# A change to a kernel

A Trainium2 kernel in raw Bass. Each change is traced through the code before it is run; then its result is given, and at the end why.

## The inputs

From the reference program:

~~~python
D_MODEL = 1024
BATCH = 1
SEQ = 1024
DEPTH = 2
DEC_BATCH = 8
DEC_SEQ = 8
PAST_LEN = 8192
PAGE_SIZE = 128
N_MIXERS = 2
N_RET_LAYERS = (DEPTH + 1) // 2
N_SSM_LAYERS = DEPTH // 2
RET_HEADS = 4
RET_DK = D_MODEL // RET_HEADS
RET_DV = 2 * RET_DK
RET_VW = RET_HEADS * RET_DV
RET_IN = 2 * RET_HEADS * RET_DK + 2 * RET_VW
SSM_DINNER = 2 * D_MODEL
SSM_HEADDIM = 64
SSM_HEADS = SSM_DINNER // SSM_HEADDIM
SSM_GROUPS = 8
SSM_DSTATE = 128
SSM_CONV = 4
SSM_CONVDIM = SSM_DINNER + 2 * SSM_GROUPS * SSM_DSTATE
SSM_IN = 2 * SSM_DINNER + 2 * SSM_GROUPS * SSM_DSTATE + SSM_HEADS
CHUNK = 128
ROPE_BASE = 10000.0
EPS = 1e-6
kernel_name = "retnet_mamba2_interleaved_decode_step"
_drawn_inputs = setup_inputs
def setup_inputs(seed: int = 0) -> dict:
    key = jax.random.key(seed)
    ks = jax.random.split(key, 24)
    nr, ns = N_RET_LAYERS, N_SSM_LAYERS
    f32 = jnp.float32
    dt0 = jnp.exp(jax.random.uniform(ks[17], (ns, SSM_HEADS), f32) * (math.log(0.1) - math.log(0.001)) + math.log(0.001))
    return {
        "x_prompt": jax.random.normal(ks[0], (BATCH, SEQ, D_MODEL), f32),
        "x_sample": jax.random.normal(ks[1], (DEC_BATCH, DEC_SEQ, D_MODEL), f32),
        "state_ret": 0.1 * jax.random.normal(ks[2], (nr, DEC_BATCH, RET_HEADS, RET_DK, RET_DV), f32),
        "state_ssm": 0.1 * jax.random.normal(ks[3], (ns, DEC_BATCH, SSM_HEADS, SSM_DSTATE, SSM_HEADDIM), f32),
        "state_conv": jax.random.normal(ks[4], (ns, DEC_BATCH, SSM_CONV - 1, SSM_CONVDIM), f32),
        "ret_norm": 1.0 + 0.02 * jax.random.normal(ks[5], (nr, D_MODEL), f32),
        "ret_w_in": jax.random.normal(ks[6], (nr, D_MODEL, RET_IN), f32) * D_MODEL ** -0.5,
        "ret_head_norm": 1.0 + 0.02 * jax.random.normal(ks[7], (nr, RET_VW), f32),
        "ret_w_out": jax.random.normal(ks[8], (nr, RET_VW, D_MODEL), f32) * RET_VW ** -0.5,
        "ssm_norm": 1.0 + 0.02 * jax.random.normal(ks[9], (ns, D_MODEL), f32),
        "ssm_w_in": jax.random.normal(ks[10], (ns, D_MODEL, SSM_IN), f32) * D_MODEL ** -0.5,
        "ssm_conv_w": jax.random.normal(ks[11], (ns, SSM_CONV, SSM_CONVDIM), f32) * SSM_CONV ** -0.5,
        "ssm_conv_b": 0.01 * jax.random.normal(ks[12], (ns, SSM_CONVDIM), f32),
        "ssm_dt_bias": dt0 + jnp.log(-jnp.expm1(-dt0)),
        "ssm_a_log": jnp.log(jax.random.uniform(ks[13], (ns, SSM_HEADS), f32, 1.0, 16.0)),
        "ssm_d": 1.0 + 0.02 * jax.random.normal(ks[14], (ns, SSM_HEADS), f32),
        "ssm_gate_norm": 1.0 + 0.02 * jax.random.normal(ks[15], (ns, SSM_DINNER), f32),
        "ssm_w_out": jax.random.normal(ks[16], (ns, SSM_DINNER, D_MODEL), f32) * SSM_DINNER ** -0.5,
        "final_norm": 1.0 + 0.02 * jax.random.normal(ks[18], (D_MODEL,), f32),
    }
def setup_inputs(seed=0):
    import zlib
    import numpy as np
    out = dict(_drawn_inputs(seed))
    spreads = {}
    factors = {'ret_head_norm': 3.385,
     'ssm_conv_b': 3.686,
     'ssm_d': 7.986,
     'ssm_gate_norm': 4.233,
     'final_norm': 2.895}
    for name, (base, spread) in spreads.items():
        noise = np.random.default_rng([zlib.crc32(name.encode()), seed]).standard_normal(out[name].shape)
        drawn = base * np.exp(spread * noise) if base else spread * noise
        out[name] = __import__('jax').numpy.asarray(drawn.astype(out[name].dtype))
    for name, factor in factors.items():
        out[name] = (out[name] * factor).astype(out[name].dtype)
    return out
~~~

## The kernel

This version passes the check below. Parts that the changes do not touch are left out, as marked.

~~~python
import numpy as np
import concourse.bass as bass
from concourse import mybir
from contextlib import ExitStack
F32 = mybir.dt.float32
F32R = mybir.dt.float32r
ALU = mybir.AluOpType
ACT = mybir.ActivationFunctionType
P = 128
D = 1024
SEQ = 1024
DB, DS = 8, 8
NS = DB * DS
T = SEQ + NS
KD = D // P
BLK = 4
TB = T // BLK
BANK = 512
NCH = SEQ // P
RH, RDK, RDV = 4, 256, 512
RIN = 2 * RH * RDK + 2 * RH * RDV
INNER = 2 * D
KI = INNER // P
SG, SHG, SDS, SHD = 8, 4, 128, 64
SHEADS = SG * SHG
# ... lines 26 to 34 left out
def shape_constants():
    half = RDK // 2
# ... lines 37 to 72 left out
    }
def dma_wait(eng, sem, n):
    eng.wait_ge(sem, 16 * n)
def held(eng, sem, value, passed):
    eng.wait_ge(sem, value)
    eng.sem_inc(passed, 1)
def phase_heads(nc, sb, ps, sem, A, out):
    PAIRS, KH, HT = RIN // P // 2, KD // 2, T // 2
# ... lines 81 to 94 stand in the diff
    with ExitStack() as ctx:
        xh = sb(ctx, "x1hi", [P, 7, KH, HT], F32R)
        with ExitStack() as c:
            xr = sb(c, "x1raw", [P, 7, KH, HT], F32)
        xl = sb(ctx, "x1lo", [P, 7, KH, HT], F32R)
# ... lines 100 to 123 stand in the diff
        (ident_in, gain_in, eps_in, squared, log, root, normed, turned, x_raw, x_hi, x22, s1_raw, s3_raw, s2_raw, s4_raw, s_hi,
# ... lines 125 to 130 stand in the diff
            sem("y1_" + n) for n in ("mm", "s1", "c11", "u2", "u3", "u4", "c22", "c21", "c12", "crossed", "roped", "tanhed", "gated"))
        stored = [sem("y1_stored0"), sem("y1_stored1")]
        def offs(t):
            return slice(TILES[t][1], TILES[t][1] + TILES[t][2])
        def by_k(t):
            w = TILES[t][2]
            return turn_ps[t % TP][:, 0:KD * w].rearrange("p (a k t) -> p a k t", a=2, k=KH)
        def slot(i):
            return bank[:, 2 * i:2 * i + 2, 0:HB]
        def quarter(s, tile, half):
            return C[s][:, tile, half * HT:(half + 1) * HT].rearrange("p (i t) -> p i t", i=2)
        def half_of(x, half):
            return x[:, half * HT:(half + 1) * HT]
        def over_pairs(eng, pair):
# ... lines 145 to 154 stand in the diff
                            pair(w, s, kind, kind, False, False)
        with nc.Block() as block:
            @block.sync
            def _(sp):
                def load_x(t):
                    h, at, w = TILES[t]
                    a, b = h * HT + at, h * HT + at + w
                    if t >= XB:
                        sp.wait_ge(turned, t - XB + 1)
                    if a < SEQ:
                        sp.dma_start(xin[0:min(b, SEQ) - a, t % XB, :], A["x_prompt"][0, a:min(b, SEQ), :]).then_inc(x_in[t], 16)
                    if b > SEQ:
                        n = max(a, SEQ)
                        sp.dma_start(xin[n - a:b - a, t % XB, :], sample[n - SEQ:b - SEQ, :]).then_inc(x_in[t], 16)
# ... lines 169 to 171 left out
                def store(u, v, s, kind):
                    for j in range(2):
# ... lines 174 to 178 left out
                        if kind == "gate":
                            sp.wait_ge(gated, 4 * u - 4 * kinds.index("gate") + 3 + j)
                        sp.dma_start(out[bass.ds((2 * u + j) * P, P), :], C[s][:, j, :]).then_inc(stored[s], 16)
                def pair(v, s, kind, prev, first, last):
                    u = 2 * v + s
                    if not first:
                        store(u - 1, v - 1 + s, 1 - s, prev)
                    if not isinstance(v, int) or u + 2 < PAIRS:
                        sp.wait_ge(raw_done, u + 2)
                        load_raw(u + 2)
# ... lines 189 to 202 stand in the diff
                store(PAIRS - 1, PAIRS // 2 - 1, 1, "gate")
                for s in range(2):
                    dma_wait(sp, stored[s], PAIRS)
            @block.tensor
            def _(pe):
                def part(s, idx, i, at):
                    for k in range(KH):
                        for j, (w, x) in enumerate(((wh, xh), (wh, xl), (wl, xh))):
                            last = nc.tensor.matmul(bank[:, 2 * at + i, 0:HB], w[s][:, idx, k, :],
                                                    x[:, idx, k, i * HB:(i + 1) * HB],
                                                    start=(k == 0 and j == 0), stop=(k == KH - 1 and j == 2))
                    if i == 1:
                        last.then_inc(mm, 1)
                def weights(u, idx):
                    pe.wait_ge(w_low, 7 * u + SPLIT.index(idx) + 1)
# ... lines 218 to 272 stand in the diff
                            pe.wait_ge(u2_done, u + 1)
                        if idx == S4:
                            pe.wait_ge(c11, u + 1)
                        for i in range(2):
                            part(s, idx, i, SLOT[idx])
                over_pairs(pe, pair)
            @block.scalar
            def _(act):
                def high(u, s, idxs):
                    for idx in idxs:
                        if idx in ADDED:
                            act.wait_ge(added, 4 * u + ADDED[idx])
                            src = wr[s][:, idx, :, :]
                        else:
# ... lines 287 to 294 stand in the diff
                    m = ms[0:w, t:t + 1]
                    nc.scalar.activation(junk[0:w, 0:D], xin[0:w, t % XB, :], ACT.Square, accum_out=m).then_inc(squared, 1)
                    act.wait_ge(squared, t + 1)
                    nc.scalar.activation(m, m, ACT.Ln, bias=eps[0:w, 0:1], scale=1.0 / D).then_inc(log, 1)
                    act.wait_ge(log, t + 1)
# ... lines 300 to 317 stand in the diff
                def tanh(u, s, n, tile, half, there):
                    Q = 4 * u - 4 * kinds.index("gate") + n
                    act.wait_ge(there, u + 1)
                    if not isinstance(u, int) or Q > 1:
                        act.wait_ge(gated, Q - 1)
# ... lines 323 to 370 stand in the diff
                    dve.wait_ge(raw_in, 32 * u + 32)
                    b11, b21, b12, b22 = raw[:, 0, 0:KH, :], raw[:, 0, KH:KD, :], raw[:, 1, 0:KH, :], raw[:, 1, KH:KD, :]
                    t1, t2, t3, t4 = (wr[s][:, idx, :, :] for idx in (T1, T2, T3, T4))
                    nc.vector.tensor_tensor(t1, b12, b11, ALU.subtract).then_inc(added, 1)
                    nc.vector.tensor_tensor(t3, b22, b12, ALU.subtract).then_inc(added, 1)
                    dve.wait_ge(added, 4 * u + 1)
                    nc.vector.tensor_tensor(t2, b22, t1, ALU.subtract).then_inc(added, 1)
                    dve.wait_ge(added, 4 * u + 3)
                    nc.vector.tensor_tensor(t4, b21, t2, ALU.subtract).then_inc(added, 1)
                def low(u, s, idxs):
                    for idx in idxs:
# ... lines 382 to 384 left out
                        if idx == T2:
                            dve.wait_ge(added, 4 * u + 4)
                        src = wr[s][:, idx, :, :] if idx in ADDED else \
                            raw[:, 1 if idx == B22 else 0, slice(0, KH) if idx == B11 else slice(KH, KD), :]
                        nc.vector.tensor_tensor(wl[s][:, idx, :, :], src, wh[s][:, idx, :, :], ALU.subtract).then_inc(w_low, 1)
                        if idx == B22:
                            dve.wait_ge(w_low, 7 * u + SPLIT.index(idx) + 1)
                            dve.sem_inc(raw_done, 1)
                def norm(t):
                    w = TILES[t][2]
# ... lines 395 to 437 stand in the diff
                    nc.vector.tensor_tensor(quarter(s, 0, 0), slot(2), s1, ALU.add).then_inc(c11, 1)
                def take_u3(u, at=4, place=3):
                    ready(u, at)
                    dve.wait_ge(u2_done, u + 1)
# ... lines 442 to 455 stand in the diff
                def take_c12(u, s, place=2):
                    ready(u, 7)
                    dve.wait_ge(u4_done, u + 1)
                    nc.vector.tensor_tensor(quarter(s, 1, 0), slot(place), u2, ALU.add).then_inc(c12, 1)
                def rope(u, s, half):
                    n = 2 * u + (0 if half else 1)
                    if not isinstance(u, int) or n:
                        dve.wait_ge(roped, n)
# ... lines 464 to 475 left out
                    nc.vector.tensor_tensor(b, prod[:, 1, :], b, ALU.add).then_inc(roped, 1)
                def gate(u, s, n, tile, half):
                    dve.wait_ge(tanhed, 4 * u - 4 * kinds.index("gate") + n + 1)
                    x = half_of(C[s][:, tile, :], half)
                    nc.vector.scalar_tensor_tensor(x, prod[:, n % 2, :], 1.0, x, ALU.add, ALU.mult).then_inc(gated, 1)
                def finish_last(u, s, kind, place=2):
                    take_c12(u, s, place)
                    if kind == "rope":
# ... lines 484 to 509 stand in the diff
                    if not last:
                        low(u + 1, 1 - s, SPLIT[0:3])
                    take_c11(u, v, s)
                    if not last:
                        low(u + 1, 1 - s, SPLIT[3:5])
                    take_u3(u)
                    if not last:
                        low(u + 1, 1 - s, SPLIT[5:7])
                    if kind == "gate":
                        gate(u, s, 0, 0, 0)
                    take_c22(u, s)
                    take_u4(u)
                    if kind == "gate":
                        gate(u, s, 1, 1, 1)
                    take_c21(u, s)
                    if kind == "rope":
                        rope(u, s, 1)
                    if kind == "gate":
# ... lines 528 to 547 stand in the diff
    NV = RDV // P
    NK = RDK // P
    with ExitStack() as ctx:
        SL = 4
        qk = sb(ctx, "r_qk", [P, SL, 2 * NK, P], F32)
        vg = sb(ctx, "r_vg", [P, SL, 2 * NV, P], F32)
        qs, gs = sb(ctx, "r_qs", [P, NK, NS], F32), sb(ctx, "r_gs", [P, NV, NS], F32)
        kks, vvs = sb(ctx, "r_kks", [P, NK, 2, NS], F32), sb(ctx, "r_vvs", [P, NV, 2, NS], F32)
        S = sb(ctx, "r_S", [P, NK, RDV], F32)
# ... lines 557 to 603 left out
        def slot(c):
            return 2 if c == NCH else c % 2
        def taken(h, c):
            return 16 * (h if c == NCH else (NCH // 2) * h + c // 2) + B
        with nc.Block() as block:
# ... lines 609 to 683 left out
            def _(pe):
# ... lines 685 to 687 left out
                def turn(n, sums, kT_in, vT_in):
                    held(pe, q["v_ev"], n + B, passed)
                    for k in range(NV):
                        last = nc.tensor.transpose(v_ps[:, k * P:(k + 1) * P], vT_in(k), ident[:, :])
                    last.then_inc(q["v_t"], 1)
                    held(pe, q["k_ev"], n + B, passed)
                    held(pe, q["sc_ev"], n + B, passed)
                    held(pe, q["ss_ev"], sums + B, passed)
                    for k in range(NK):
                        last = nc.tensor.transpose(k_ps[:, k * P:(k + 1) * P], kT_in(k), ident[:, :])
                    last.then_inc(q["k_t"], 1)
# ... lines 699 to 715 left out
                def sample(h, c):
# ... lines 717 to 720 left out
                    for k in ks:
                        at = (k * DB + c) * NS
# ... lines 723 to 732 left out
                def group(h, first=False, more=True):
                    for c in range(NCH):
# ... lines 735 to 749 left out
                        if c or not first:
                            turned = prep(h1, c1) + 1 if following else 9 * RH
# ... lines 752 to 782 left out
                    turned = prep(h + 1, 0) + 1 if more else 9 * RH
# ... lines 784 to 974 left out
def phase_ssd(nc, sb, ps, sem, A, O, room, xn_dram, params, rows_dram, dtail, lnb, etot, etot_s, g_dram, ss_dram, weights, stale):
    W = SHG * SHD
# ... lines 977 to 980 left out
    H, NT = SHEADS, NCH + 1
# ... lines 982 to 985 left out
    with ExitStack() as ctx:
        SL = 4
        DH = 2
        hi, lo, raw, whi, wlo, mid, th, zb_even = room
# ... lines 990 to 1029 left out
        bank = ps(ctx, "s_ps", [P, 6, BANK])
# ... lines 1031 to 1039 left out
        x_high, x_low, c_in, c_turned, c_taken, d_loaded, d_high, d_low, mm, step, clamped, tr, trd, sums, rows_out = (
# ... lines 1041 to 1057 left out
        def slot(c):
            return 2 if c == NCH else c % 2
        def taken(g, c):
            return 16 * (g if c == NCH else (NCH // 2) * g + c // 2) + B
        def padded(x, h):
            at = h * 3 * SHD - (h % 2) * SHD
# ... lines 1064 to 1086 left out
        with nc.Block() as block:
            @block.sync
            def _(sp):
# ... lines 1090 to 1142 left out
                def load_x(b):
                    sp.dma_start(xraw[b], xn_dram.rearrange("(k p) t -> p k t", p=P)[:, :, b * TB:(b + 1) * TB]
                                 ).then_inc(x_in[b], 16)
# ... lines 1146 to 1202 left out
            def _(pe):
                for n in names:
                    pe.sem_inc(q[n], B)
                def unit(G, S, order=None):
# ... lines 1207 to 1219 left out
                def turn(g, c, par):
                    n, r = prep(g, c), width(c)
                    held(pe, q["tok"], n + B, passed)
                    nc.tensor.transpose(t_ps[0:r, 0:P], zb[par][:, 0, cols(c)], ident[:, :])
                    for k in range(NX):
                        last = nc.tensor.transpose(t_ps[0:r, P + k * P:2 * P + k * P], zb[par][:, XS + k, cols(c)], ident[:, :])
                    last.then_inc(q["turned"], 1)
# ... lines 1227 to 1380 left out
            def _(act):
# ... lines 1382 to 1483 left out
                def group(g, par, first=False, more=True, beyond=True):
                    for c in range(NCH):
# ... lines 1486 to 1516 left out
                        if not more:
# ... lines 1518 to 1525 left out
                            at = slice(c * BANK, (c + 1) * BANK)
# ... lines 1527 to 1578 left out
                for i in range(EARLY):
                    S = early_unit(i)
# ... lines 1581 to 1731 left out
            def _(dve):
# ... lines 1733 to 1795 left out
                        nc.vector.tensor_tensor(yc[:, :, 0:r], crossed[:, :, 0:r], by[:, :, 0:r], ALU.mult).then_inc(q["part"], 1)
# ... lines 1797 to 1814 left out
                def group(g, par, more=True, beyond=True):
                    for c in range(NCH):
# ... lines 1817 to 1823 left out
                        add = st_ps[:, 0:W].rearrange("p (h n) -> p h n", h=SHG)
# ... lines 1825 to 1851 left out
                def block_low(b):
                    for i in range(2):
                        dve.wait_ge(x_high, 2 * b + i + 1)
                        v = (slice(None), slice(i * KD // 2, (i + 1) * KD // 2))
                        at = v + (slice(b * TB, (b + 1) * TB),)
# ... lines 1857 to 1935 left out
def split_weights(nc, sem, tag, w, gain, hn, raw, whi, wlo):
# ... lines 1937 to 1942 left out
    def high(act, k):
        if k == 0:
            dma_wait(act, hn_in, 1)
        dma_wait(act, w_in[k], 1)
        nc.scalar.activation(whi[:, k, :], raw[:, k, :], ACT.Copy, scale=hn[:, k:k + 1]).then_inc(high_done, 1)
    def low(dve, k):
        if k == 0:
            dma_wait(dve, hn_in, 1)
        dve.wait_ge(high_done, k + 1)
        nc.vector.scalar_tensor_tensor(wlo[:, k, :], raw[:, k, :], hn[:, k:k + 1], whi[:, k, :],
                                       ALU.mult, ALU.subtract).then_inc(low_done, 1)
    parts = Weights()
    parts.load_gain, parts.load, parts.high, parts.low = load_gain, load, high, low
    return parts
def phase_mix(nc, sb, ps, sem, tag, A, whi, wlo, NG, scale, g_dram, ss_dram, resid, gain, stale, h_dram=None,
              turned_dram=None, y=None):
    NT, PARTS, KP = NCH + 1, 4, KI // 4
# ... lines 1960 to 1963 left out
    with ExitStack() as ctx:
# ... lines 1965 to 1970 left out
        gB = sb(ctx, tag + "gB", [P, D], F32)
# ... lines 1972 to 1978 left out
        consts, ready, g_log, g_root, scaled, hi_done, lo_done, mm, added, squared, log, root, normed, turned, xT_done = (
            sem(tag + n) for n in ("consts", "ready", "g_log", "g_root", "scaled", "hi_done", "lo_done", "mm", "added",
                                   "squared", "log", "root", "normed", "turned", "xT_done"))
        def part(t, i):
            return PARTS * t + i + 1
# ... lines 1984 to 1987 left out
        with nc.Block() as block:
# ... lines 1989 to 2041 left out
            def _(pe):
# ... lines 2043 to 2049 left out
                def turn(t):
# ... lines 2051 to 2074 left out
            def _(act):
# ... lines 2076 to 2083 left out
                def high(t, i):
                    act.wait_ge(scaled, part(t, i))
                    if t >= 2 and i == 0:
                        act.wait_ge(mm, t - 1)
                    v = (slice(None), t % 2, ks(i), slice(0, rows[t]))
                    nc.scalar.activation(ghi[v], gr[v], ACT.Copy).then_inc(hi_done, 1)
# ... lines 2090 to 2121 left out
            def _(dve):
# ... lines 2123 to 2129 left out
                def low(t, i):
                    dve.wait_ge(hi_done, part(t, i))
                    v = (slice(None), t % 2, ks(i), slice(0, rows[t]))
                    nc.vector.tensor_tensor(glo[v], gr[v], ghi[v], ALU.subtract).then_inc(lo_done, 1)
# ... lines 2134 to 2161 left out
def program(nc, A, O):
    with ExitStack() as top:
        def sb(ctx, name, shape, dt):
            return ctx.enter_context(nc.sbuf_tensor(name, shape, dt))
# ... lines 2166 to 2168 left out
        def sem(name):
            in_use.append(nc.alloc_semaphore(name=name))
            return in_use[-1]
# ... lines 2172 to 2187 left out
        with ExitStack() as c:
            whi = sb(c, "w2hi", [P, KI, D], F32R)
            with ExitStack() as c1:
                raw = sb(c1, "w2raw", [P, KI, D], F32)
# ... lines 2192 to 2229 left out
def kernel(**inputs):
# ... lines 2231 to 2234 left out
    A = {n: nc.dram_tensor(f"in_{n}", arrays[f"in_{n}"].shape, F32, kind="ExternalInput").ap() for n in _INS}
    for n, a in shape_constants().items():
        arrays[f"const_{n}"] = a
        A[n] = nc.dram_tensor(f"const_{n}", a.shape, F32, kind="ExternalInput").ap()
# ... lines 2239 to 2242 left out
~~~

## The check

Each version is built for the chip and then run in the instruction-level simulator with its race detector on. The run must end, and the outputs must be finite and agree with the reference within bounds. A version can fail by a data race, a semaphore race, a deadlock, NaN or inf, wrong values, a read of memory that it has not written, or a refusal by the build. The simulator fills memory that was never written with NaN and refuses most reads of bytes that still belong to an earlier tile.

## Change 1, to the kernel above

~~~diff
--- before.py
+++ after.py
@@ -81,14 +81,15 @@
     HB = HT // 2
     TILES = [(h, P * j, min(P, HT - P * j)) for h in range(2) for j in range((HT + P - 1) // P)]
     NT, NH = len(TILES), len(TILES) // 2
-    XB, TP = 4, 3
+    XB, TP = 3, 3
     ORDER = (0, 1, 2, 3, 4, 5, 6)
-    ORDER_0 = (0, 2, 5, 1, 4, 3, 6)
+    ORDER_1 = (0, 2, 5, 3, 1, 4, 6)
     A11, S2, A12, S3, S1, A22, S4 = range(7)
+    A21 = S4
     B11, T2, B21, T3, T1, T4, B22 = range(7)
     SPLIT = (B11, B21, B22, T3, T1, T2, T4)
     ADDED = {T1: 1, T3: 2, T2: 3, T4: 4}
-    SLOT, SLOT_0 = (0, 1, 2, 3, 0, 1, 2), (0, 1, 2, 2, 0, 3, 1)
+    SLOT, SLOT_1 = (0, 1, 2, 3, 0, 1, 2), (0, 0, 2, 1, 2, 3, 1)
     kinds = ["rope"] * (RH * RDK // P) + ["copy"] * (INNER // P // 2) + ["gate"] * (INNER // P // 2)
     w_v = A["ret_w_in"][0, :, :].rearrange("(k p) n -> p k n", p=P)
     sample = A["x_sample"].rearrange("b s d -> (b s) d")
@@ -100,24 +101,26 @@
         raw = sb(ctx, "w1raw", [P, 2, KD, P], F32)
         sums = sb(ctx, "y1sums", [P, 3, 2, HB], F32)
         s1, u2, u3 = sums[:, 0, :, :], sums[:, 1, :, :], sums[:, 2, :, :]
-        cos, sin = sb(ctx, "y1cos", [P, T], F32), sb(ctx, "y1sin", [P, T], F32)
-        junk = cos
+        junk = sums.rearrange("p a i t -> p (a i t)")
         ident = sb(ctx, "x1ident", [P, P], F32)
         ms, eps = sb(ctx, "x1ms", [P, NT], F32), sb(ctx, "x1eps", [P, 1], F32)
+        with ExitStack() as c:
+            sb(c, "room_w1", [P, 4, KH, P], F32)
+            xin = sb(c, "x1in", [P, XB, D], F32)
         wh, wl, wr, C = [], [], [], []
         for s in range(2):
-            if s == 1:
-                with ExitStack() as c:
-                    xin = sb(c, "x1in", [P, XB, D], F32)
-                    gB = sb(c, "x1gain", [P, D], F32)
-                    rawA = sb(c, "x1first", [P, 2, KH, HT], F32)
             wh.append(sb(ctx, f"w1hi{s}", [P, 7, KH, P], F32R))
             with ExitStack() as c:
                 wr.append(sb(c, f"w1sum{s}", [P, 7, KH, P], F32))
             wl.append(sb(ctx, f"w1lo{s}", [P, 7, KH, P], F32R))
             if s == 1:
+                with ExitStack() as c:
+                    gB = sb(c, "x1gain", [P, D], F32)
+                    rawA = sb(c, "x1first", [P, 2, KH, HT], F32)
+                cos, sin = sb(ctx, "y1cos", [P, T], F32), sb(ctx, "y1sin", [P, T], F32)
                 prod = sb(ctx, "y1prod", [P, 2, HT], F32)
             C.append(sb(ctx, f"y1out{s}", [P, 2, T], F32))
+        first_hi, first_lo = wh[0][:, 0:4, :, :], wl[0][:, 3:7, :, :]
         bank = ps(ctx, "p1ps", [P, 8, BANK])
         turn_ps = [bank[:, 2 + 2 * i:4 + 2 * i, :].rearrange("p a n -> p (a n)") for i in range(TP)]
         x_in = [sem(f"x1_in{t}") for t in range(NT)]
@@ -125,6 +128,7 @@
          xa, xs1, xs3, xs2, xs4, s4_hi) = (sem("x1_" + n) for n in (
              "ident_in", "gain_in", "eps_in", "squared", "log", "root", "normed", "turned", "raw", "hi", "22", "s1_raw", "s3_raw",
              "s2_raw", "s4_raw", "s_hi", "a", "s1", "s3", "s2", "s4", "s4_hi"))
+        units, taken, raw_first = sem("y1_units"), sem("y1_taken"), sem("x1_raw_first")
         raw_in, raw_done, added, w_high, w_low, tables_in = (
             sem("w1_" + n) for n in ("raw_in", "raw_done", "added", "high", "low", "tables_in"))
         mm, s1_done, c11, u2_done, u3_done, u4_done, c22, c21, c12, crossed, roped, tanhed, gated = (
@@ -145,10 +149,10 @@
             for v in range(PAIRS // 2):
                 u = 2 * v
                 kind, prev = kinds[u], kinds[u - 1] if v else None
-                if v == 0 or v == PAIRS // 2 - 1 or kind != prev:
+                if v < 2 or v == PAIRS // 2 - 1 or kind != prev:
                     for s in range(2):
                         pair(v, s, kind, prev if s == 0 else kind, u + s == 0, u + s == PAIRS - 1)
-                elif kinds[u - 2] != kind or v == 1 or kinds[u - 3] != kind:
+                elif v == 2 or kinds[u - 3] != kind:
                     end = next(e for e in range(v, PAIRS // 2) if e == PAIRS // 2 - 1 or kinds[2 * e] != kind)
                     with eng.Fori(v, end) as w:
                         for s in range(2):
@@ -189,14 +193,14 @@
                 sp.dma_start(ident[:, :], A["ident"]).then_inc(ident_in, 16)
                 load_x(0)
                 sp.dma_start(gB[:, :], A["ret_norm"][0, :].unsqueeze(0).to_broadcast([P, D])).then_inc(gain_in, 16)
-                for t in range(1, XB):
-                    load_x(t)
+                load_x(1)
+                load_x(2)
                 load_raw(0)
                 for t in range(XB, NT):
                     load_x(t)
                 sp.wait_ge(raw_done, 1)
                 load_raw(1)
-                sp.wait_ge(squared, NT)
+                sp.wait_ge(s1_raw, 2)
                 sp.dma_start(cos[:, :], A["cos"]).then_inc(tables_in, 16)
                 sp.dma_start(sin[:, :], A["sin"]).then_inc(tables_in, 16)
                 over_pairs(sp, pair)
@@ -218,55 +222,82 @@
                 def turn(t):
                     w = TILES[t][2]
                     if t >= TP:
-                        pe.wait_ge(*((x_hi, t - TP + 1) if t - TP < NH else (x22, t - TP - NH + 1)))
+                        pe.wait_ge(*((xa, t - TP + 1) if t - TP < NH else (s2_raw, t - TP - NH + 1)))
                     pe.wait_ge(normed, t + 1)
                     for k in range(KD):
                         last = nc.tensor.transpose(turn_ps[t % TP][:, k * w:(k + 1) * w], xin[0:w, t % XB, k * P:(k + 1) * P],
                                                    ident[0:w, 0:w])
                     last.then_inc(turned, 1)
+                def unit(b, j):
+                    n, h, i = 2 * b + j, b // 2, b % 2
+                    pe.wait_ge(w_low, j + 1)
+                    pe.wait_ge(x22 if h else xa, NH if i else HB // P + 1)
+                    if n >= 2:
+                        pe.wait_ge(taken, n - 1)
+                    for kk in range(KD):
+                        half, k = kk // KH, kk % KH
+                        idx = (A21, A22)[half] if h else (A11, A12)[half]
+                        for p, (w, x) in enumerate(((first_hi, xh), (first_hi, xl), (first_lo, xh))):
+                            last = nc.tensor.matmul(bank[:, n % 2, 0:HB], w[:, 2 * j + half, k, :],
+                                                    x[:, idx, k, i * HB:(i + 1) * HB],
+                                                    start=(kk == 0 and p == 0), stop=(kk == KD - 1 and p == 2))
+                    last.then_inc(units, 1)
                 def first_pair():
-                    operand = {A11: xa, A12: xa, A22: x22, S1: xs1, S2: xs2, S3: xs3, S4: xs4}
-                    def product(idx, i):
-                        weights(0, idx)
-                        pe.wait_ge(operand[idx], NH if i else HB // P + 1)
-                        if idx == A12:
-                            pe.wait_ge(x22, 3)
-                        if idx == A22:
-                            pe.wait_ge(x22, 4)
+                    dma_wait(pe, ident_in, 1)
+                    for t in range(4):
+                        turn(t)
+                    unit(0, 0)
+                    turn(4)
+                    unit(0, 1)
+                    turn(5)
+                    turn(6)
+                    unit(1, 0)
+                    turn(7)
+                    unit(1, 1)
+                    turn(8)
+                    turn(9)
+                    for b in range(2, 4):
+                        for j in range(2):
+                            unit(b, j)
+                    pe.wait_ge(units, 8)
+                    pe.sem_inc(mm, 7)
+                def second_pair():
+                    operand = {S1: xs1, S2: xs2, S3: xs3, S4: xs4}
+                    for idx in ORDER_1:
+                        weights(1, idx)
+                        if idx == A11:
+                            pe.wait_ge(taken, 8)
+                            pe.wait_ge(s2_raw, NT - NH)
                         if idx == S2:
-                            pe.wait_ge(x22, 5)
+                            pe.wait_ge(s1_done, 2)
                         if idx == S1:
-                            pe.wait_ge(s1_done, 1)
-                        if idx == S3:
-                            pe.wait_ge(c11, 1)
+                            pe.wait_ge(c11, 2)
                         if idx == S4:
-                            pe.wait_ge(u2_done, 1)
-                        part(0, idx, i, SLOT_0[idx])
-                    dma_wait(pe, ident_in, 1)
-                    between = {5: 0, 6: 1}
-                    for t in range(NT):
-                        turn(t)
-                        if t in between:
-                            product(A11, between[t])
-                    for idx in ORDER_0[1:]:
+                            pe.wait_ge(u3_done, 2)
                         for i in range(2):
-                            product(idx, i)
+                            if idx in operand:
+                                pe.wait_ge(operand[idx], i + 1)
+                            part(1, idx, i, SLOT_1[idx])
                 def pair(v, s, kind, prev, first, last):
                     u = 2 * v + s
                     if first:
                         first_pair()
                         return
+                    if isinstance(v, int) and u == 1:
+                        second_pair()
+                        return
+                    follows = isinstance(v, int) and u == 2
                     for idx in ORDER:
                         weights(u, idx)
                         if idx == A11:
                             pe.wait_ge(c22, u)
                             pe.wait_ge(u4_done, u)
                         if idx == S2:
-                            pe.wait_ge(c12 if isinstance(v, int) and v == 0 else c21, u)
+                            pe.wait_ge(c12 if follows else c21, u)
                         if idx == A12:
                             pe.wait_ge(c12, u)
                         if idx == S3:
-                            pe.wait_ge(c21 if isinstance(v, int) and v == 0 else u3_done, u)
+                            pe.wait_ge(c21 if follows else u3_done, u)
                         if idx == S1:
                             pe.wait_ge(s1_done, u + 1)
                         if idx == A22:
@@ -287,8 +318,11 @@
                             act.wait_ge(raw_in, 32 * u + 32)
                             src = raw[:, 1 if idx == B22 else 0, slice(0, KH) if idx == B11 else slice(KH, KD), :]
                         nc.scalar.activation(wh[s][:, idx, :, :], src, ACT.Copy).then_inc(w_high, 1)
-                def split_next(u, s):
-                    high(u, s, SPLIT)
+                def high_first():
+                    for j in range(2):
+                        act.wait_ge(raw_in, 32)
+                        nc.scalar.activation(first_hi[:, 2 * j:2 * j + 2, :, :],
+                                             raw[:, j, :, :].rearrange("p (h k) n -> p h k n", h=2), ACT.Copy).then_inc(w_high, 6 if j else 1)
                 def roots(t):
                     w = TILES[t][2]
                     dma_wait(act, x_in[t], 2 if TILES[t][0] * HT + TILES[t][1] < SEQ < TILES[t][0] * HT + TILES[t][1] + w else 1)
@@ -300,18 +334,18 @@
                     nc.scalar.activation(m, m, ACT.Exp, scale=-0.5).then_inc(root, 1)
                 def take(t):
                     act.wait_ge(turned, t + 1)
+                    first, second = (A11, A12) if TILES[t][0] == 0 else (A21, A22)
+                    nc.scalar.activation(xh[:, first, :, offs(t)], by_k(t)[:, 0, :, :], ACT.Copy)
+                    nc.scalar.activation(xh[:, second, :, offs(t)], by_k(t)[:, 1, :, :], ACT.Copy).then_inc(x_hi, 1)
                     if TILES[t][0] == 0:
-                        nc.scalar.activation(rawA[:, :, :, offs(t)], by_k(t), ACT.Copy).then_inc(x_raw, 1)
-                        nc.scalar.activation(xh[:, A11:A12 + 1:A12 - A11, :, offs(t)], by_k(t), ACT.Copy).then_inc(x_hi, 1)
-                    else:
-                        nc.scalar.activation(xh[:, A22, :, offs(t)], by_k(t)[:, 1, :, :], ACT.Copy).then_inc(x_hi, 1)
-                def high_sums(t):
-                    n = t - NH + 1
-                    for idx, there in ((S3, s3_raw), (S2, s2_raw), (S1, s1_raw)):
-                        act.wait_ge(there, n)
-                        nc.scalar.activation(xh[:, idx, :, offs(t)], xr[:, idx, :, offs(t)], ACT.Copy).then_inc(s_hi, 1)
-                    act.wait_ge(s4_raw, n)
-                    nc.scalar.activation(xh[:, S4, :, offs(t)], xr[:, S4, :, offs(t)], ACT.Copy).then_inc(s4_hi, 1)
+                        nc.scalar.activation(rawA[:, 0, :, offs(t)], by_k(t)[:, 0, :, :], ACT.Copy).then_inc(x_raw, 1)
+                def take_unit(n):
+                    b, j = n // 2, n % 2
+                    act.wait_ge(units, n + 1)
+                    nc.scalar.activation(C[0][:, j, b * HB:(b + 1) * HB], bank[:, n % 2, 0:HB], ACT.Copy).then_inc(taken, 1)
+                def high_sum(idx, i):
+                    v = (slice(None), idx, slice(None), slice(i * HB, (i + 1) * HB))
+                    nc.scalar.activation(xh[v], xr[v], ACT.Copy).then_inc(s4_hi if idx == S4 else s_hi, 1)
                 def save_first(u):
                     act.wait_ge(mm, 7 * u + 1)
                     nc.scalar.activation(s1, slot(0), ACT.Copy).then_inc(s1_done, 1)
@@ -323,48 +357,63 @@
                     nc.scalar.activation(prod[:, n % 2, :], half_of(C[s][:, tile, :], half), ACT.Tanh, scale=0.5).then_inc(tanhed, 1)
                 def pair(v, s, kind, prev, first, last):
                     u = 2 * v + s
-                    if not first:
-                        act.wait_ge(u2_done, u)
-                        act.wait_ge(c11, u)
-                        save_first(u)
+                    if first:
+                        return
+                    act.wait_ge(u2_done, u)
+                    act.wait_ge(c11, u)
+                    save_first(u)
+                    if isinstance(v, int) and u == 1:
+                        for i in range(2):
+                            act.wait_ge(s4_raw, i + 1)
+                            high_sum(S4, i)
                     if prev == "gate":
                         tanh(u - 1, 1 - s, 3, 1, 0, c12)
                     if not last:
-                        if first:
-                            act.wait_ge(turned, NT)
-                        else:
-                            act.wait_ge(mm, 7 * u)
-                        split_next(u + 1, 1 - s)
+                        act.wait_ge(mm, 7 * u)
+                        high(u + 1, 1 - s, SPLIT)
                     if kind == "gate":
                         tanh(u, s, 0, 0, 0, c11)
                         tanh(u, s, 1, 1, 1, c22)
                         tanh(u, s, 2, 0, 1, c21)
                 nc.scalar.preload_act_table_set("natural_log_exp_and_others")
                 act.wait_ge(eps_in, 1)
-                for t in range(NT + 2):
+                for t in range(NT + 1):
                     if t < NT:
                         roots(t)
-                    if 1 <= t <= NT:
+                    if t >= 1:
                         take(t - 1)
-                    if t == XB:
-                        split_next(0, 0)
-                    if t == NH + 4:
-                        save_first(0)
-                    if t >= NH + 2:
-                        high_sums(t - 2)
+                    if t == 2:
+                        high_first()
+                    if t in (6, 7, 8, 9):
+                        take_unit(t - 6)
+                high(1, 1, SPLIT[0:3])
+                take_unit(4)
+                high(1, 1, SPLIT[3:7])
+                act.wait_ge(s3_raw, NT - NH)
+                for i in range(2):
+                    high_sum(S3, i)
+                take_unit(5)
+                act.wait_ge(s2_raw, NT - NH)
+                for i in range(2):
+                    high_sum(S2, i)
+                take_unit(6)
+                for i in range(2):
+                    act.wait_ge(s1_raw, i + 1)
+                    high_sum(S1, i)
+                take_unit(7)
                 over_pairs(act, pair)
                 tanh(PAIRS - 1, 1, 3, 1, 0, c12)
             @block.gpsimd
             def _(pool):
-                pool.wait_ge(x_raw, NH)
-                for t in range(NH, NT):
-                    n = t - NH + 1
-                    pool.wait_ge(s2_raw, n)
-                    nc.gpsimd.tensor_tensor(xr[:, S4, :, offs(t)], rawA[:, 1, :, offs(t - NH)], xr[:, S2, :, offs(t)],
-                                            ALU.subtract).then_inc(s4_raw, 1)
-                    pool.wait_ge(s4_hi, n)
-                    nc.gpsimd.tensor_tensor(xl[:, S4, :, offs(t)], xr[:, S4, :, offs(t)], xh[:, S4, :, offs(t)],
-                                            ALU.subtract).then_inc(xs4, 1)
+                pool.wait_ge(s2_raw, NT - NH)
+                pool.wait_ge(mm, 7)
+                for i in range(2):
+                    at = slice(i * HB, (i + 1) * HB)
+                    nc.gpsimd.tensor_tensor(xr[:, S4, :, at], rawA[:, 1, :, at], xr[:, S2, :, at], ALU.subtract).then_inc(s4_raw, 1)
+                for i in range(2):
+                    at = slice(i * HB, (i + 1) * HB)
+                    pool.wait_ge(s4_hi, i + 1)
+                    nc.gpsimd.tensor_tensor(xl[:, S4, :, at], xr[:, S4, :, at], xh[:, S4, :, at], ALU.subtract).then_inc(xs4, 1)
             @block.vector
             def _(dve):
                 def add_weights(u, s):
@@ -395,43 +444,46 @@
                     dve.wait_ge(root, t + 1)
                     nc.vector.scalar_tensor_tensor(xin[0:w, t % XB, :], xin[0:w, t % XB, :], ms[0:w, t:t + 1], gB[0:w, :],
                                                    ALU.mult, ALU.mult).then_inc(normed, 1)
+                def low_first():
+                    for j in range(2):
+                        dve.wait_ge(w_high, j + 1)
+                        nc.vector.tensor_tensor(first_lo[:, 2 * j:2 * j + 2, :, :], raw[:, j, :, :].rearrange(
+                            "p (h k) n -> p h k n", h=2), first_hi[:, 2 * j:2 * j + 2, :, :], ALU.subtract).then_inc(w_low, 6 if j else 1)
+                    dve.wait_ge(w_low, 7)
+                    dve.sem_inc(raw_done, 1)
                 def first_half(t):
                     dve.wait_ge(x_hi, t + 1)
-                    nc.vector.tensor_tensor(xl[:, A11:A12 + 1:A12 - A11, :, offs(t)], rawA[:, :, :, offs(t)],
+                    nc.vector.tensor_copy(rawA[:, 1, :, offs(t)], by_k(t)[:, 1, :, :]).then_inc(raw_first, 1)
+                    dve.wait_ge(x_raw, t + 1)
+                    nc.vector.tensor_tensor(xl[:, A11:A12 + 1:A12 - A11, :, offs(t)], by_k(t),
                                             xh[:, A11:A12 + 1:A12 - A11, :, offs(t)], ALU.subtract).then_inc(xa, 1)
                 def second_half(t):
                     n, first = t - NH + 1, rawA[:, 0, :, offs(t - NH)]
                     a21, a22 = by_k(t)[:, 0, :, :], by_k(t)[:, 1, :, :]
-                    dve.wait_ge(turned, t + 1)
                     dve.wait_ge(x_hi, t + 1)
+                    nc.vector.tensor_tensor(xl[:, A21, :, offs(t)], a21, xh[:, A21, :, offs(t)], ALU.subtract)
+                    nc.vector.tensor_tensor(xl[:, A22, :, offs(t)], a22, xh[:, A22, :, offs(t)], ALU.subtract).then_inc(x22, 1)
                     nc.vector.tensor_tensor(xr[:, S3, :, offs(t)], first, a21, ALU.subtract).then_inc(s3_raw, 1)
-                    nc.vector.tensor_tensor(xl[:, A22, :, offs(t)], a22, xh[:, A22, :, offs(t)], ALU.subtract)
                     dve.wait_ge(s3_raw, n)
                     nc.vector.tensor_tensor(xr[:, S2, :, offs(t)], a22, xr[:, S3, :, offs(t)], ALU.subtract).then_inc(s2_raw, 1)
-                    dve.wait_ge(s2_raw, n)
-                    dve.sem_inc(x22, 1)
-                    nc.vector.tensor_tensor(xr[:, S1, :, offs(t)], xr[:, S2, :, offs(t)], first, ALU.add).then_inc(s1_raw, 1)
-                def low_sums(t):
-                    n = t - NH + 1
-                    for i, (idx, done) in enumerate(((S3, xs3), (S2, xs2), (S1, xs1))):
-                        dve.wait_ge(s_hi, 3 * n - 2 + i)
-                        if idx == S3:
-                            dve.wait_ge(s2_raw, n)
-                        if idx == S2:
-                            dve.wait_ge(s1_raw, n)
-                            dve.wait_ge(s4_raw, n)
-                        nc.vector.tensor_tensor(xl[:, idx, :, offs(t)], xr[:, idx, :, offs(t)], xh[:, idx, :, offs(t)],
-                                                ALU.subtract).then_inc(done, 1)
+                def block(idx, i):
+                    return slice(None), idx, slice(None), slice(i * HB, (i + 1) * HB)
+                def add_first(i):
+                    nc.vector.tensor_tensor(xr[block(S1, i)], xr[block(S2, i)], rawA[block(0, i)], ALU.add).then_inc(s1_raw, 1)
+                def low_sum(idx, i, done, n):
+                    v = block(idx, i)
+                    dve.wait_ge(s_hi, n)
+                    nc.vector.tensor_tensor(xl[v], xr[v], xh[v], ALU.subtract).then_inc(done, 1)
                 def ready(u, at, v=None, s=None):
                     dve.wait_ge(mm, 7 * u + at)
                     if v is not None and (not isinstance(v, int) or v):
                         dve.wait_ge(stored[s], 32 * v)
-                def take_u2(u, at=2):
+                def take_u2(u, at=2, place=1):
                     ready(u, at)
                     dve.wait_ge(s1_done, u + 1)
                     if not isinstance(u, int) or u:
                         dve.wait_ge(c12, u)
-                    nc.vector.tensor_tensor(u2, slot(1), s1, ALU.add).then_inc(u2_done, 1)
+                    nc.vector.tensor_tensor(u2, slot(place), s1, ALU.add).then_inc(u2_done, 1)
                 def take_c11(u, v, s, at=3):
                     ready(u, at, v, s)
                     dve.wait_ge(s1_done, u + 1)
@@ -442,14 +494,14 @@
                     if not isinstance(u, int) or u:
                         dve.wait_ge(c21, u)
                     nc.vector.tensor_tensor(u3, slot(place), u2, ALU.add).then_inc(u3_done, 1)
-                def take_u4(u):
-                    ready(u, 5)
+                def take_u4(u, at=5, place=0):
+                    ready(u, at)
                     dve.wait_ge(u3_done, u + 1)
-                    nc.vector.tensor_tensor(u2, slot(0), u2, ALU.add).then_inc(u4_done, 1)
-                def take_c22(u, s):
-                    ready(u, 5)
+                    nc.vector.tensor_tensor(u2, slot(place), u2, ALU.add).then_inc(u4_done, 1)
+                def take_c22(u, s, at=5, place=0):
+                    ready(u, at)
                     dve.wait_ge(u3_done, u + 1)
-                    nc.vector.tensor_tensor(quarter(s, 1, 1), slot(0), u3, ALU.add).then_inc(c22, 1)
+                    nc.vector.tensor_tensor(quarter(s, 1, 1), slot(place), u3, ALU.add).then_inc(c22, 1)
                 def take_c21(u, s, at=6, place=1):
                     ready(u, at)
                     nc.vector.tensor_tensor(quarter(s, 0, 1), slot(place), u3, ALU.add).then_inc(c21, 1)
@@ -484,26 +536,30 @@
                         rope(u, s, 0)
                     if kind == "gate":
                         gate(u, s, 3, 1, 0)
-                def first_pair():
-                    dve.wait_ge(turned, NT)
-                    take_c11(0, 0, 0, 2)
-                    add_weights(1, 1)
-                    take_u2(0, 4)
-                    low(1, 1, SPLIT[0:3])
-                    take_u3(0, 6, 2)
-                    take_c22(0, 0)
-                    take_u4(0)
-                    take_c21(0, 0, 3, 3)
-                    low(1, 1, SPLIT[3:7])
+                def second_pair():
+                    take_c11(1, 0, 1, 2)
+                    low_sum(S1, 0, xs1, 5)
+                    low_sum(S1, 1, xs1, 6)
+                    add_weights(2, 0)
+                    low(2, 0, SPLIT[0:3])
+                    take_u2(1, 5, 0)
+                    take_u3(1, 5, 1)
+                    take_u4(1, 6, 2)
+                    take_c22(1, 1, 6, 2)
+                    take_c21(1, 1, 3, 3)
+                    low(2, 0, SPLIT[3:7])
                     dma_wait(dve, tables_in, 2)
-                    dve.wait_ge(s4_raw, NT - NH)
                     rope(0, 0, 1)
+                    rope(0, 0, 0)
+                    rope(1, 1, 1)
                 def pair(v, s, kind, prev, first, last):
                     u = 2 * v + s
                     if first:
-                        first_pair()
                         return
-                    finish_last(u - 1, 1 - s, prev, 1 if isinstance(v, int) and v == 0 else 2)
+                    if isinstance(v, int) and u == 1:
+                        second_pair()
+                        return
+                    finish_last(u - 1, 1 - s, prev, 1 if isinstance(v, int) and u == 2 else 2)
                     if not last:
                         add_weights(u + 1, 1 - s)
                     take_u2(u)
@@ -528,20 +584,31 @@
                         gate(u, s, 2, 0, 1)
                 nc.vector.memset(eps[:, :], EPS).then_inc(eps_in, 1)
                 dma_wait(dve, gain_in, 1)
-                for t in range(NT + 2):
+                for t in range(NT + 1):
                     if t < NT:
                         norm(t)
-                    if t == XB:
-                        add_weights(0, 0)
-                    if 1 <= t <= NT:
+                    if t >= 1:
                         if t - 1 < NH:
                             first_half(t - 1)
                         else:
                             second_half(t - 1)
-                    if t == XB:
-                        low(0, 0, SPLIT)
-                    if t >= NH + 2:
-                        low_sums(t - 2)
+                    if t == 2:
+                        low_first()
+                dve.wait_ge(s2_raw, NT - NH)
+                dve.sem_inc(added, 4)
+                add_weights(1, 1)
+                low(1, 1, SPLIT)
+                add_first(0)
+                add_first(1)
+                low_sum(S3, 0, xs3, 1)
+                low_sum(S3, 1, xs3, 2)
+                dve.wait_ge(s1_raw, 2)
+                for i in range(2):
+                    dve.wait_ge(s4_raw, i + 1)
+                    low_sum(S2, i, xs2, 3 + i)
+                dve.wait_ge(taken, 8)
+                for done in (s1_done, c11, u2_done, u3_done, u4_done, c22, c21, c12):
+                    dve.sem_inc(done, 1)
                 over_pairs(dve, pair)
                 finish_last(PAIRS - 1, 1, "gate")
 def phase_retention(nc, sb, ps, sem, A, O, proj, g_dram, ss_dram, weights, stale):
~~~

### Trace

1. Hunks in order.
   - Constants: `XB` 4→3, `ORDER_1`, `SLOT_1`, `A21 = S4`.
   - Allocation: `junk` moves onto `sums`. `xin` moves behind `room_w1` under `wh[0]`/`wl[0]`. `gB`/`rawA` move under `cos`, `sin`, `prod`, `C[1]`. `first_hi`/`first_lo` are views.
   - Semaphores `units`, `taken`, `raw_first` are added.
   - `over_pairs` unrolls v=0 and v=1.
   - SP: x loads, and the table loads wait on `s1_raw`.
   - PE: `turn`, `unit`, `first_pair`, `second_pair`, `follows`.
   - ACT: `high_first`, `take`, `take_unit`, `high_sum`, `pair`, main loop.
   - Pool: S4 by halves.
   - DVE: `low_first`, `first_half`, `second_half`, `low_sum`, `place` arguments, `second_pair`, main loop, presets of eight semaphores.

2. Sizes. T=1088, HT=544, HB=272; tiles per half are 128,128,128,128,32, so NT=10 and NH=5. PAIRS=24.

3. Does `xin` collide with the first weights? `room_w1` is 4·4·128·4 = 8192 bytes, and `xin` is 3·4096 = 12288, so it occupies [8192,20480). `wh[0]` is [0,14336) and `wl[0]` is [14336,28672). `first_hi` is [0,8192); `first_lo` starts at 14336+3·2048 = 20480. They are disjoint from `xin`. Unit 2 rewrites these bytes: ACT after `act.wait_ge(mm, 7 * u)` with u=1, DVE after `dve.wait_ge(taken, 8)`, both later than the last turn and unit.

4. Does `rawA` collide with its successors? From one base, `gB` is [0,4096) and `rawA` [4096,21504). `cos` is [0,4352), `sin` to 8704, `prod` to 13056, `C[1]` to 21760. Table DMAs wait `sp.wait_ge(s1_raw, 2)`, after both `add_first`, the last readers of `rawA[:,0]`. Pool reads `rawA[:,1]` until `s4_raw` 2; DVE waits for that in the S2 `low_sum` loop before `second_pair` writes `C[1]` or `prod`. This aliasing holds. `junk` needs 1024 of 1632 elements; Squares are ordered before `u2`/`u3` through `root`, and `s1` follows on ACT after its waits on `squared`.

5. A21 shares index S4 of `xh`/`xl`. Pool writes `xr[:, S4]` (the bytes of `xl`) only after `pool.wait_ge(mm, 7)`, which PE raises after `pe.wait_ge(units, 8)`. ACT overwrites `xh` S4 after `s4_raw`. No unit still reads A21 then.

6. Is there a cycle in the first pair? `unit(0,0)` needs `xa`≥3 and `w_low`≥1. `turn(5)` needs `xa`≥3, `turn(7)` `xa`≥5, `turn(8)` `s2_raw`≥1. `unit(1,0)` needs `taken`≥1, which ACT gives at t=6 after `roots(6)` and `take(5)`; `load_x(6)` needs `turned`≥4, and `turn(5)` precedes that unit. `unit(1,1)` needs `taken`≥2, given at t=7 after `take(6)`, whose turn is earlier in PE order. `take(8)` needs `turn(8)`, behind `unit(1,1)`, already released. Unit 7 needs `taken`≥6; `take_unit(5)` follows `high(1,1,...)` and the S3 sums, which need `added` and `s3_raw`, neither dependent on unit 7. It progresses.

7. Counts. `w_high` and `w_low` reach 1+6 = 7; `mm` takes 7; `added` 4. `s1_done` is raised by DVE before `u2_done`, and ACT waits `u2_done`≥1 before its own increment, so the two are ordered. The Trainium skill (main page) says compute semaphores increment by 1. The printed code already passes other amounts to `sem_inc`, but `then_inc(..., 6)` on an ACT or DVE instruction is new. Whether the builder takes it is not shown; this is a small open risk.

8. Second pair slots. A11→0, A12→2, A22→3, S3→1, S2→0, S1→2, S4→1, with `mm` 8..14 in that order. `take_c11(...,2)` waits 9 (slot 2), `take_u2(1,5,0)` 12, `take_u3(1,5,1)` 12, u4/c22 13 on slot 2, c21 10 on slot 3, c12 14 on slot 1. Reuse waits: S2 on `s1_done` 2, S1 on `c11` 2, S4 on `u3_done` 2. Unit 2 waits `c12` for slot 1 and `c21` for slot 3. The algebra is the old one with moved slots. Rope counts run n=0,1,2, then 3 in `finish_last`.

9. Loop ranges: Fori(2,4), Fori(5,8), Fori(9,11); v=0,1,4,8,11 are unrolled. All 12 are covered.

10. Turned PSUM. `by_k(t)` takes columns 0:KD·w of a two-bank area. ACT in `take(t)` for half 0 now issues xh A11, then xh A12 with `then_inc(x_hi, 1)`, then `rawA[:, 0, ...]` from `by_k(t)[:, 0, :, :]` with `then_inc(x_raw, 1)`. DVE in `first_half` does `dve.wait_ge(x_hi, t + 1)` and at once `tensor_copy(rawA[:, 1, ...], by_k(t)[:, 1, :, :])`; only afterwards `dve.wait_ge(x_raw, t + 1)`. So ACT's third read and DVE's copy are mutually unordered. Do they share a bank?
   - t=0..3, w=128: 1024 columns; a=0 is columns 0:512, a=1 is 512:1024. Banks 2+2i and 3+2i are separate, so nothing meets.
   - t=4, w=32: 256 columns; a=0 is 0:128, a=1 is 128:256. `turn_ps[1]` starts at bank 4, so both lie in bank 4, in all 128 partitions.
   At t=4 ACT and DVE read bank 4 together with no semaphore between them: both are released at `x_hi`=5.

11. Was this ordered before? The removed code did the `x_raw` copy before the `x_hi` one on ACT, and DVE read `rawA` from SBUF, so no such overlap existed. The Trainium skill's PSUM page says two engines on one bank and quadrant collide even when both read and the columns are disjoint; different banks are clean. The `x_raw` wait before the two-bank subtraction separates that later read, but it comes one instruction too late for the copy.

12. Other PSUM meetings: `second_half` starts after `x_hi`, and ACT reads nothing more of h=1 tiles. `take_unit(n)` reads bank n%2 while PE writes the other; unit n waits `taken` n−1. `turn(t)` waits `xa`, whose DVE read waited `x_raw`. These close.

13. Weighing: data flow, aliasing, slots and counts all check out. One unordered pair stands: `rawA[:, 0]` copy on ACT against `rawA[:, 1]` copy on DVE in bank 4 for the 32-wide tile, early in the run and likely concurrent on most schedules. It corrupts no order of writes, so it fails only if the check counts read against read in a bank. The increment of 6 is the lesser doubt. The forecast is a PSUM bank conflict, with a real chance of a pass.

Verdict before the run: it fails with a data race (chance of passing: 40 in 100).

### Result

The version failed with a data race.

~~~text
PsumBankConflict: PSUM bank conflict (core 0): DVE READ(p1ps) and the earlier Activation READ(p1ps) both use PSUM bank 4, partitions 0-31, and nothing orders them: the earlier instruction is Activation instruction #35 and engine DVE is only synchronized with Activation instructions through #34.
Prior Instruction I-3691 : ACT Activation out=[dt.float32@x1first_set+512:[[4352, 128], [544, 4], [1, 32]]] in=[dt.float32@p1ps_set+2048:[[4096, 128], [1, 128]], 0, 1, 0] func=ActivationFunctionType.Copy  update:S[x1_raw]++1
Current Instruction I-4333 : DVE TensorCopy wait:S[x1_hi]>=5 out=[dt.float32@x1first_set+2688:[[4352, 128], [544, 4], [1, 32]]] in=[dt.float32@p1ps_set+2176:[[4096, 128], [1, 128]]]  update:S[x1_raw_first]++1
~~~

## Trying a fix

Step 10 of the trace found it: in the 32-wide tile t=4, Activation #35 (`x1_raw`) and the DVE copy released by `x1_hi`>=5 read p1ps at bytes 2048 and 2176 of one set, both bank 4. The repair can put the existing `x_raw` wait before that copy.

~~~diff
--- before.py
+++ after.py
@@ -454,6 +454,6 @@
                 def first_half(t):
                     dve.wait_ge(x_hi, t + 1)
+                    dve.wait_ge(x_raw, t + 1)
                     nc.vector.tensor_copy(rawA[:, 1, :, offs(t)], by_k(t)[:, 1, :, :]).then_inc(raw_first, 1)
-                    dve.wait_ge(x_raw, t + 1)
                     nc.vector.tensor_tensor(xl[:, A11:A12 + 1:A12 - A11, :, offs(t)], by_k(t),
                                             xh[:, A11:A12 + 1:A12 - A11, :, offs(t)], ALU.subtract).then_inc(xa, 1)
~~~

The Activation engine raises `x_raw` on its last read of the turned tile, so both DVE reads now follow every Activation read, and `turn` still waits for `xa`. No count changes, and the Activation engine reaches `x_raw` without waiting for this DVE work, so no cycle arises. `second_half` reads only after the last Activation read. The remaining risk is a later fault in the second pair or its reused memory that this conflict hid; the recount found none, so a pass is likely. Chance of passing: 85 in 100.

The patched version passed the check.

The pass bears out that the missing order was the fault. The patch cures it but orders more than needed: the 128-wide tiles, whose halves lie in separate banks, also wait, giving up the overlap of the two copies there. The cause's "at bytes 2048 and 2176" is false: these offsets count fp32 elements, 512 to a bank, hence bank 4. The patched version was not run on a chip.

## Why change 1 failed

The rule is that two engines may not use one PSUM bank on the same partitions without an order between them, reads against reads included. It comes from the message, and the Trainium skill's PSUM page agrees, counting by quadrants of 32 partitions. Before the change DVE read `rawA` in SBUF, so these PSUM reads could not meet.

On a chip, if the reads overlap in time, the page says the run completes with an error and colliding reads mostly return wrong data. Not run on a chip.

The trace in hindsight. Step 10 decided it, and its finding holds. Only its "both are released at `x_hi`=5" is inexact: the Activation engine raises `x_hi` itself and goes on to its third read without waiting for it; the DVE copy alone is released by it.

Step 13's condition, "fails only if the check counts read against read", was met: the message reports a READ against a READ. The page's rule cited in step 11 is about the chip and did not by itself say what the check counts.

Step 7 left open whether the builder takes `then_inc(..., 6)`. Both versions were built and run, so the build accepts it; a simulator pass does not settle the chip. The patched version keeps that increment and, by its pass, shows no second fault to this check.

To carry over. When a change makes two engines read different parts of one PSUM tile, compute the banks for the narrowest tile as well as the full one. Parts in separate banks at full width can share one in the remainder tile, and then even two reads in the same quadrant of 32 partitions need an order between them.
